# A change to a kernel

A Trainium2 kernel in Tile. Each change is traced through the code before it is run; then its result is given, and at the end why.

## The inputs

From the reference program:

~~~python
D_MODEL = 1024
BATCH = 1
SEQ = 256
DEPTH = 2
CHUNK = 64
EPS = 1e-6
CONV_CH = D_MODEL // 2
CONV_WIDTH = 31
GLA_HEADS = 4
GLA_DK = D_MODEL // 16
GLA_DV = D_MODEL // 8
GLA_GATE_RANK = 16
GLA_GATE_TAU = 16.0
FOX_HEADS = 16
FOX_HD = D_MODEL // FOX_HEADS
Q_BLOCK = 128
PEER_HEADS = 8
PEER_NKEYS = 128
PEER_N = PEER_NKEYS * PEER_NKEYS
PEER_QDIM = 256
PEER_TOPK = 16
PEER_TOKEN_BLOCK = 128
EVEN_IN = 2 * CONV_CH + 2 * GLA_HEADS * GLA_DK + 2 * GLA_HEADS * GLA_DV + GLA_GATE_RANK
ODD_IN = 3 * FOX_HEADS * FOX_HD + FOX_HEADS
DEPTH_2 = 1
N_Q_HEADS = 8
N_KV_HEADS = 2
HEAD_DIM = 64
Q_GROUP = N_Q_HEADS // N_KV_HEADS
ATT_WIDTH = N_Q_HEADS * HEAD_DIM
KV_WIDTH = N_KV_HEADS * HEAD_DIM
WINDOW = 128
ATT_BLOCK = 128
SGU_WIDTH = D_MODEL // 2
SGU_GROUPS = 8
SGU_GROUP_DIM = SGU_WIDTH // SGU_GROUPS
SGU_CHUNK = 128
N_BRANCHES = 2
IN_WIDTH = ATT_WIDTH + 2 * KV_WIDTH + 2 * SGU_WIDTH + N_BRANCHES * D_MODEL
D_FF = 256 * ((8 * D_MODEL // 3 + 255) // 256)
def setup_inputs(seed=0):
    out = dict(first_inputs(seed))
    for name, value in second_inputs(seed + 1).items():
        if name != "x":
            out[name + "_2"] = value
    return out
def setup_inputs(seed=0):
    import zlib
    import numpy as np
    out = dict(_drawn_inputs(seed))
    spreads = {}
    factors = {'ev_conv_ln_b': 4.533,
     'ev_gate_b': 2.918,
     'od_q_norm_g': 4.445,
     'od_k_norm_g': 4.658,
     'ffn_norm': 3.79,
     'q_norm_2': 8.0,
     'k_norm_2': 8.0,
     'sinks_2': 115.264,
     'sgu_norm_2': 5.371,
     'conv_b_2': 4.786,
     'b_s_2': 3.157,
     'ffn_norm_2': 2.836}
    for name, (base, spread) in spreads.items():
        noise = np.random.default_rng([zlib.crc32(name.encode()), seed]).standard_normal(out[name].shape)
        drawn = base * np.exp(spread * noise) if base else spread * noise
        out[name] = jnp.asarray(drawn.astype(out[name].dtype))
    for name, factor in factors.items():
        out[name] = (out[name] * factor).astype(out[name].dtype)
    return out
~~~

## The kernel

This version passes the check below. Parts that the changes do not touch are left out, as marked.

~~~python
from collections import deque
from contextlib import ExitStack
import numpy as np
import concourse.bass as bass
import concourse.tile as tile
from concourse import mybir
from concourse._compat import with_exitstack
F32 = mybir.dt.float32
F32R = mybir.dt.float32r
BF16 = mybir.dt.bfloat16
I32 = mybir.dt.int32
U32 = mybir.dt.uint32
AF = mybir.ActivationFunctionType
OP = mybir.AluOpType
AX = mybir.AxisListType
PSUM = bass.MemoryType.PSUM
P = 128
S = 256
D = 1024
KD = 8
EPS = 1e-6
NEG = -1e30
# ... lines 23 to 26 left out
NCH = 128
# ... lines 28 to 33 left out
def _cols(v):
    return np.asarray(v).reshape(-1, P).T
def _blk_t(w):
    c = w.shape[1] // P
    return w.reshape(KD, P, c, P).transpose(2, 1, 0, 3).reshape(c, P, KD * P)
def _layout_cols():
    names = [("ev_norm", 8), ("od_norm", 8), ("ffn0", 8), ("ffn1", 8), ("mix2", 8), ("ffn2", 8),
             ("convw", 4 * CONVW), ("convb", 4), ("lng", 4), ("lnb", 4), ("glag", 1),
             ("odq", 1), ("odk", 1), ("q2", 1), ("k2", 1), ("sinks", 8),
             ("cw2", 3 * NUP), ("cb2", NUP), ("fgb", 16)]
    off, at = {}, 0
# ... lines 45 to 49 left out
def _head_perm():
    order = []
    for i in range(4):
        for h in (i, i + 4):
            order.extend(range(h * 64, (h + 1) * 64))
    return np.array(order)
def _constants():
    i = np.arange(P)
    ident = np.eye(P, dtype=np.float32)
    ones = np.ones((P, P), np.float32)
    bd64 = (i[:, None] // 64 == i[None, :] // 64).astype(np.float32)
    upper = (i[:, None] <= i[None, :]).astype(np.float32)
    tri64 = upper * bd64 / 16.0
    iota = np.broadcast_to(i.astype(np.float32), (P, P))
    causal = np.where(i[:, None] >= i[None, :], 0.0, NEG).astype(np.float32)
    lm = []
    for half in LEVELS:
        blk = i // (2 * half)
        second = (i // half) % 2
        lm.append(((blk[:, None] == blk[None, :]) & (second[:, None] == 0) & (second[None, :] == 1)))
    lm.append(i[:, None] == i[None, :])
    lmask = np.stack(lm, 1).astype(np.float32).reshape(P, 7 * P)
    qi = i[:, None]
    kj = np.arange(2 * P)[None, :]
    dist = qi + P - kj
    valid = (dist >= 0) & (dist < P)
    slopes = np.exp2(-8.0 * (np.arange(8, dtype=np.float32) + 1.0) / 8)
# ... lines 77 to 88 stand in the diff
    for a in range(16):
        for b in range(16):
            if (a + 1) * (b + 1) <= 16:
                out.append((a, b))
    return out
assert len(_pairs()) == NCAND
def host_layout(v):
    v = {k: np.asarray(x) for k, x in v.items()}
    o = dict(_constants())
    o["xT"] = v["x"][0].reshape(S, KD, P).transpose(2, 1, 0)
    def rep(a, n):
        return np.broadcast_to(np.asarray(a).reshape(1, -1), (P, n))
    two = lambda a: np.concatenate([a, a]).reshape(P, 1)
    parts = {
        "ev_norm": _cols(v["ev_norm_mix"][0]), "od_norm": _cols(v["od_norm_mix"][0]),
        "ffn0": _cols(v["ffn_norm"][0]), "ffn1": _cols(v["ffn_norm"][1]),
        "mix2": _cols(v["mix_norm_2"][0]), "ffn2": _cols(v["ffn_norm_2"][0]),
        "convw": v["ev_conv_w"][0].reshape(CONVW, 4, P).transpose(2, 1, 0).reshape(P, 4 * CONVW),
        "convb": _cols(v["ev_conv_b"][0]), "lng": _cols(v["ev_conv_ln_g"][0]),
        "lnb": _cols(v["ev_conv_ln_b"][0]), "glag": _cols(v["ev_gla_norm_g"][0]),
        "odq": two(v["od_q_norm_g"][0]), "odk": two(v["od_k_norm_g"][0]),
        "q2": two(v["q_norm_2"][0]), "k2": two(v["k_norm_2"][0]),
        "sinks": rep(v["sinks_2"][0], 8),
        "cw2": v["conv_w_2"][0].reshape(3, NUP, P).transpose(2, 1, 0).reshape(P, 3 * NUP),
        "cb2": _cols(v["conv_b_2"][0]), "fgb": rep(v["od_fgate_b"][0], 16),
    }
    o["colp"] = np.concatenate([parts[n] for n in COLS], 1)
    o["gw2"] = np.concatenate([v["ev_gate_w2"][0], v["ev_gate_b"]], 0)
    o["sgug"] = rep(v["sgu_norm_2"][0], 512)
    o["wsT"] = v["w_s_2"][0].transpose(2, 0, 1).reshape(P, 8 * P)
    o["bs"] = v["b_s_2"][0].reshape(1, 8 * P)
    w = v["ev_w_in"][0]
    o["glrw"] = w[:, 2560:2576].reshape(KD, P, 16).transpose(1, 0, 2).reshape(P, KD * 16)
    nat = lambda m: m.reshape(4, 2, P, 512).transpose(0, 2, 1, 3).reshape(4, P, D)
    aval, agate = _blk_t(w[:, 0:512]), _blk_t(w[:, 512:1024])
    inter = np.stack([aval, agate], 1).reshape(8, P, D)
    o["s_even"] = np.concatenate([
        inter, _blk_t(w[:, 1280:1536]), _blk_t(w[:, 1024:1280]), nat(w[:, 1536:2048]),
        _blk_t(w[:, 2048:2560]), _blk_t(v["ev_w_out"][0])])
# ... lines 128 to 134 stand in the diff
        o[f"keys{l}"] = v["peer_keys"][l].reshape(16, P, P).transpose(2, 0, 1).reshape(P, 16 * P)
        o[f"s_u{l}"] = v["peer_u"][l].reshape(P, P, KD, P).transpose(1, 3, 2, 0).reshape(NCH, P, D)
        o[f"s_v{l}"] = v["peer_v"][l].reshape(P, P, D).transpose(1, 0, 2)
    w = v["w_in_2"][0]
    hp = _head_perm()
# ... lines 140 to 147 stand in the diff
    o["s_down"] = (v["w_down_2"][0].reshape(NFF, P, KD, P).transpose(2, 0, 1, 3)
                   .reshape(NFF, 8, P, P).transpose(0, 2, 1, 3).reshape(NFF, P, D))
    return {k: np.ascontiguousarray(x) for k, x in o.items()}
STREAM = [("s_even", 28), ("s_wq0", 16), ("s_u0", NCH), ("s_v0", NCH), ("s_odd", 32), ("s_wq1", 16),
          ("s_u1", NCH), ("s_v1", NCH), ("s_mix2", 46), ("s_up", NUP), ("s_down", NFF)]
class Background:
    def __init__(self):
        self.q = deque()
        self.credit = 0.0
    def add(self, gen):
        self.q.append(gen)
    def _one(self):
        try:
            return next(self.q[0])
        except StopIteration:
            self.q.popleft()
            return 0.0
    def run(self, ns):
        if not self.q:
# ... lines 167 to 169 left out
        while self.q and self.credit > 0:
            self.credit -= self._one()
    def drain(self):
        while self.q:
            self._one()
        self.credit = 0.0
class Flow:
    def __init__(self):
        self.active = []
    def add(self, gen):
        self.active.append(gen)
    def step(self):
        self.active = [g for g in self.active if next(g, self) is not self]
    def drain(self):
        while self.active:
            self.step()
class Stream:
    def __init__(self, nc, pool, aps, raw, parts, look):
        self.nc, self.pool, self.aps = nc, pool, aps
        self.raw_n, self.parts_n, self.look = raw, parts, look
        self.raws, self.split = deque(), deque()
        self.i_dma = self.i_split = self.i_use = 0
        self.n = len(aps)
    def _dma(self):
        t = self.pool.tile([P, D], F32, tag="w_raw", name="w_raw", bufs=self.raw_n)
        self.nc.sync.dma_start(t, self.aps[self.i_dma])
        self.raws.append(t)
        self.i_dma += 1
    def _split(self):
        nc = self.nc
        while self.i_dma < min(self.n, self.i_split + self.raw_n):
            self._dma()
        raw = self.raws.popleft()
        hi = self.pool.tile([P, D], F32R, tag="w_hi", name="w_hi", bufs=self.parts_n)
        lo = self.pool.tile([P, D], F32R, tag="w_lo", name="w_lo", bufs=self.parts_n)
        nc.scalar.activation(hi, raw, AF.Copy)
        nc.vector.tensor_sub(lo, raw, hi.bitcast(F32))
        self.split.append((hi, lo))
        self.i_split += 1
    def prime(self):
        while self.i_split < min(self.n, self.i_use + self.look):
            self._split()
    def get(self, held=0):
        self.i_use += 1
        while self.i_split < min(self.n, self.i_use + min(self.look, self.parts_n - 1 - held)):
# ... lines 215 to 217 left out
def body(ctx: ExitStack, tc: tile.TileContext, a, out, phases=(0, 6)):
    nc = tc.nc
    ctx.enter_context(tc.manual_schedule())
    base = ctx.enter_context(tc.tile_pool(name="base", bufs=1))
    ring = ctx.enter_context(tc.tile_pool(name="ring", bufs=1))
    psum = ctx.enter_context(tc.tile_pool(name="psum", bufs=1, space=PSUM))
    def pj(name="pj"):
        return psum.tile([P, 512], F32, tag="pj", name=name, bufs=2)
    def pa(name="pa"):
        return psum.tile([P, 512], F32, tag="pa", name=name, bufs=2)
    def acc(i, name="acc"):
        return psum.tile([P, 512], F32, tag=f"acc{i}", name=f"{name}{i}")
# ... lines 230 to 232 left out
    epst = base.tile([P, 1], F32, name="epst")
# ... lines 234 to 239 left out
    ident, ones, bd64, upper, tri64, iota, causal = [cb[:, i * P:(i + 1) * P] for i in range(7)]
    def col(name, i=0, n=1):
        at, w = COLS[name]
        assert i + n <= w
        return cols[:, at + i:at + i + n]
# ... lines 245 to 250 left out
    flow = Flow()
    def mm(o, l, r, start, stop):
        nc.tensor.matmul(o, l, r, start=start, stop=stop, skip_group_check=True)
    def mm3(o, l, r, start, stop):
        mm(o, l[0], r[0], start, False)
        mm(o, l[0], r[1], False, False)
        mm(o, l[1], r[0], False, stop)
    def split_to(hi, lo, src):
        nc.scalar.activation(hi, src, AF.Copy)
        nc.vector.tensor_sub(lo, src, hi.bitcast(F32))
# ... lines 261 to 263 left out
    def preload(func):
        nc.scalar.activation(scr, epst, func)
    def bcast_rows(o, src):
        nc.tensor.transpose(o, src.to_broadcast([P, P]), ident)
    def norm_h(pool, gain, room=None):
        h = new_h(pool)
        if room is None:
            room = pool.tile([P, KD, S], F32, name="n_room")
        ps = pa("n_ps")
        for k in range(KD):
            nc.scalar.activation(room[:, k], xT[:, k], AF.Square)
            for tb in range(2):
                mm(ps[:, tb:tb + 1], room[:, k, tb * P:(tb + 1) * P], ones[:, 0:1], k + tb == 0, k == KD - 1)
        rs = base.tile([P, 2], F32, name="n_rs", tag="n_rs")
        nc.scalar.activation(rs, ps[:, 0:2], AF.Sqrt, bias=epst, scale=1.0 / D)
        nc.vector.reciprocal(rs, rs)
        rb = pa("n_rb")
        for tb in range(2):
            bcast_rows(rb[:, tb * P:(tb + 1) * P], rs[:, tb:tb + 1])
        if st.i_use == 0:
            st.prime()
        for k in range(KD + 1):
            if k < KD:
                nc.vector.scalar_tensor_tensor(room[:, k], xT[:, k], col(gain, k), rb[:, :S],
                                               op0=OP.mult, op1=OP.mult)
                nc.scalar.activation(h[0][:, k], room[:, k], AF.Copy)
            if k > 0:
                nc.vector.tensor_sub(h[1][:, k - 1], room[:, k - 1], h[0][:, k - 1].bitcast(F32))
        return h
    def proj_t(h, o, ks=tuple(range(KD)), w=None, w_off=0, first=True, last=True):
        if w is None:
            w = st.get()
        for k in ks:
            wk = [t[:, w_off + k * P:w_off + (k + 1) * P] for t in w]
            mm3(o, wk, [t[:, k] for t in h], first and k == ks[0], last and k == ks[-1])
    def out_proj(y, n0=0):
        for n in range(n0, KD):
            ps = pj("wo")
            proj_t(y, ps[:, :S])
            residual(n, ps[:, :S])
            if n == KD - 3:
                preload(AF.Sqrt)
# ... lines 306 to 309 left out
    def residual(n, ps):
        nc.vector.tensor_add(xT[:, n], xT[:, n], ps)
    def even():
        with ExitStack() as es:
            sp = es.enter_context(tc.tile_pool(name="ev", bufs=1))
            tp = es.enter_context(tc.tile_pool(name="ev_t", bufs=2))
# ... lines 316 to 322 left out
            f2 = lambda t: t.rearrange("p a b -> p (a b)")
# ... lines 324 to 331 left out
            vn = sp.tile([P, 2, 512], F32, name="vn")
# ... lines 333 to 339 left out
            def decays():
# ... lines 341 to 355 left out
                zab = tp.tile([P, 512], F32, name="zab", tag="t512")
# ... lines 357 to 408 left out
            flow.drain()
            def levels():
# ... lines 411 to 425 left out
                for half, z in zip(LEVELS, zs):
                    nb = 512 // (2 * half)
                    bb = f2(bT).rearrange("p (b t) -> p b t", t=2 * half)
# ... lines 429 to 455 left out
            flow.drain()
            def states():
                for c in range(3):
                    tb, r = divmod(c, 2)
                    ps = pa("s_ps")
                    for p in range(2):
                        for e in range(2):
                            hd = 2 * p + e
# ... lines 464 to 477 left out
            def inner(hd, tb):
                p, e = divmod(hd, 2)
                pr = slice(e * 64, (e + 1) * 64)
# ... lines 481 to 499 left out
            def head_norm(p):
                ps = pa("o_ps")
                sq = tp.tile([P, 512], F32, name="osq", tag="t512")
# ... lines 503 to 506 left out
                rs = tp.tile([P, 4], F32, name="ors", tag="ors")
# ... lines 508 to 510 left out
                rb = pa("rb")
# ... lines 512 to 522 left out
            def layer_norm():
# ... lines 524 to 535 left out
                sq = sp.tile([P, 4, S], F32, name="csq")
# ... lines 537 to 547 left out
                rb = pa("rs_b")
# ... lines 549 to 559 left out
            for hd in range(4):
# ... lines 561 to 565 left out
                if hd == 2:
                    bg.drain()
# ... lines 568 to 580 left out
            po = [pj("wo") for _ in range(2)]
# ... lines 582 to 584 left out
            flow.drain()
# ... lines 586 to 589 left out
    def peer(l):
        with ExitStack() as es:
            sp = es.enter_context(tc.tile_pool(name=f"pe{l}", bufs=1))
            tp = es.enter_context(tc.tile_pool(name=f"pe_t{l}", bufs=2))
            X = sp.tile([P, NCH, S], F32, name="X")
# ... lines 595 to 624 left out
            def topk(b, tb):
                e, hd = b % 2, b // 2
# ... lines 627 to 697 left out
            def gates():
# ... lines 699 to 718 left out
                def put(t0, g):
                    gt = g.rearrange("p (t c) -> p c t", t=GT)
                    c = done["c"]
                    if c > 0:
                        nc.vector.tensor_mul(X[:, 0:c, t0:t0 + GT], gt[:, 0:c], X[:, 0:c, t0:t0 + GT])
                    if c < NCH:
                        nc.vector.tensor_copy(X[:, c:NCH, t0:t0 + GT], gt[:, c:NCH])
# ... lines 726 to 728 left out
                for s in range(n + 2):
# ... lines 730 to 735 left out
                    yield G_COST
            def score(b):
                ps = pa("sc_ps")
                for tb in range(2):
                    mm(ps[:, tb * P:(tb + 1) * P], qT[:, b, tb * P:(tb + 1) * P], keys[:, b * P:(b + 1) * P],
                       tb == 0, tb == 1)
                nc.scalar.activation(sc[:, b].rearrange("p t n -> p (t n)"), ps[:, :S], AF.Copy)
                for tb in range(2):
                    bg.add(topk(b, tb))
            for b in range(16):
                ps = pj("pq")
                proj_t(h, ps[:, :S])
                nc.scalar.activation(qT[:, b], ps[:, :S], AF.Copy)
# ... lines 749 to 752 left out
            bg.add(route())
            bg.add(gates())
            for c in range(NCH):
                if c >= first_temp:
                    while len(bg.q) > 1:
                        bg._one()
                ps = pj("pu")
                proj_t(h, ps[:, :S])
                td = done["t"]
                if td < S:
                    nc.scalar.activation(X[:, c, td:], ps[:, td:S], AF.Gelu)
                if td > 0:
                    gl = tp.tile([P, S], F32, name="gl", tag="gl")
                    nc.scalar.activation(gl[:, :td], ps[:, :td], AF.Gelu)
                    nc.vector.tensor_mul(X[:, c, :td], X[:, c, :td], gl[:, :td])
                done["c"] = c + 1
                bg.run(U_SLACK)
            bg.drain()
            wq = deque()
            def wsplit(c):
                j = c % KD
                wh, wl = h[0][:, j:j + 2], h[1][:, j:j + 2]
                split_to(wh.rearrange("p a b -> p (a b)"), wl.rearrange("p a b -> p (a b)"),
                         X[:, c:c + 2].rearrange("p a b -> p (a b)"))
                wq.append((wh, wl))
            va = [acc(i, "pv") for i in range(4)]
            wsplit(0)
            for c in range(NCH):
                if c % 2 == 0:
                    if c + 2 < NCH:
                        wsplit(c + 2)
                    wcur = wq.popleft()
                vb = st.get()
                for db in range(KD):
                    mm3(va[db // 2][:, (db % 2) * S:(db % 2 + 1) * S], [t[:, db * P:(db + 1) * P] for t in vb],
                        [t[:, c % 2] for t in wcur], c == 0 and db % 2 == 0, c == NCH - 1)
# ... lines 789 to 906 stand in the diff
            wsT = sp.tile([P, 8, P], F32, name="wsT")
# ... lines 908 to 924 stand in the diff
                    mm3(ps[:, tb * P:(tb + 1) * P], [t[:, k, tb * P:(tb + 1) * P] for t in h],
# ... lines 926 to 932 stand in the diff
                    k = 2 * j + kk
# ... lines 934 to 1025 stand in the diff
                for j in range(4):
                    w = st.get()
                    for r in range(2):
                        n = 2 * j + r
                        ps = pj("o_ps")
                        proj_t(y, ps[:, :S], (0, 1, 2, 3), w=w, w_off=r * 512)
                        if nm == "a":
                            nc.vector.tensor_mul(gt[:, n], gt[:, n], ps[:, :S])
                        else:
# ... lines 1035 to 1044 stand in the diff
            tp = es.enter_context(tc.tile_pool(name="ml_t", bufs=2))
            h = norm_h(sp, "ffn2")
            m = (sp.tile([P, NFF, S], F32R, name="m_hi"), sp.tile([P, NFF, S], F32R, name="m_lo"))
            def conv(ps, b):
                z = tp.tile([P, S], F32, name="z", tag="z", bufs=4)
                w = lambda j: col("cw2", 3 * b + j)
                nc.scalar.activation(z, ps[:, :S], AF.Identity, scale=w(2), bias=col("cb2", b))
                for j in (1, 0):
                    s = 2 - j
                    nc.vector.scalar_tensor_tensor(z[:, s:], ps[:, :S - s], w(j), z[:, s:], op0=OP.mult, op1=OP.add)
                return z
            for i in range(NFF):
                zz = []
                for e in range(2):
                    ps = pj("up")
                    proj_t(h, ps[:, :S])
                    zz.append(conv(ps, i + e * NFF))
                sg = tp.tile([P, S], F32, name="sg", tag="sg")
                nc.scalar.activation(sg, zz[0], AF.Silu)
                nc.vector.tensor_mul(sg, sg, zz[1])
                split_to(m[0][:, i], m[1][:, i], sg)
            w = None
            for n in range(KD):
                ps = pj("dn")
                for i in range(NFF):
# ... lines 1070 to 1072 left out
                    mm3(ps[:, :S], [t[:, (f % 8) * P:(f % 8 + 1) * P] for t in w], [t[:, i] for t in m],
                        i == 0, i == NFF - 1)
                residual(n, ps[:, :S])
                nc.sync.dma_start(out[:, n], xT[:, n])
    steps = [even, lambda: peer(0), odd, lambda: peer(1), mix2, mlp]
# ... lines 1078 to 1081 left out
def kernel(**inputs):
    import concourse.bacc as bacc
    from concourse.bass_utils import run_bass_kernel_spmd
    arrays = host_layout(inputs)
    nc = bacc.Bacc("TRN2", target_bir_lowering=False, num_devices=1)
    aps = {k: nc.dram_tensor(f"in_{k}", x.shape, F32, kind="ExternalInput").ap() for k, x in arrays.items()}
# ... lines 1088 to 1090 left out
    r = run_bass_kernel_spmd(nc, [{f"in_{k}": x for k, x in arrays.items()}], core_ids=[0])
    y = r.results[0]["out_xT"]
    return np.ascontiguousarray(y.transpose(2, 1, 0).reshape(1, S, D))
~~~

## The check

Each version is built for the chip and then run in the instruction-level simulator with its race detector on. The run must end, and the outputs must be finite and agree with the reference within bounds. A version can fail by a data race, a semaphore race, a deadlock, NaN or inf, wrong values, a read of memory that it has not written, or a refusal by the build. The simulator fills memory that was never written with NaN and refuses most reads of bytes that still belong to an earlier tile. Tile gives a tile its slot at its first write; tiles of one tag take their slots in the order in which the code first writes them, while other ready work may be reordered; a deadlock over slots is found when the kernel is built.

## Change 1, to the kernel above

~~~diff
--- before.py
+++ after.py
@@ -77,12 +77,12 @@
     alibi = np.where(valid[:, None, :], -slopes[None, :, None] * dist[:, None, :].astype(np.float32), NEG)
     sel = np.zeros((P, 16, P), np.float32)
     for h in range(16):
-        sel[h, h, :] = 1.0
+        sel[h, h, :] = sel[32 + h, h, :] = 1.0
     return {
         "c_base": np.concatenate([ident, ones, bd64, upper, tri64, iota, causal], 1).astype(np.float32),
         "c_lmask": lmask,
         "c_alibi": alibi.astype(np.float32).reshape(P, 8 * 2 * P),
-        "c_sel": sel[:16].reshape(16, 16 * P),
+        "c_sel": sel.reshape(P, 16 * P),
     }
 def _pairs():
     out = []
@@ -128,7 +128,8 @@
     w = v["od_w_in"][0]
     o["fzw"] = w[:, 3072:3088].reshape(KD, P, 16).transpose(1, 0, 2).reshape(P, KD * 16)
     o["s_odd"] = np.concatenate([
-        w[:, 2048:3072].reshape(KD, P, D), _blk_t(w[:, 0:1024]), _blk_t(w[:, 1024:2048]),
+        w[:, 2048:3072].reshape(KD, P, D),
+        np.stack([_blk_t(w[:, 0:1024]), _blk_t(w[:, 1024:2048])], 1).reshape(16, P, D),
         _blk_t(v["od_w_out"][0])])
     for l in range(2):
         o[f"s_wq{l}"] = _blk_t(v["peer_wq"][l])
@@ -140,8 +141,8 @@
     half = lambda m: m.reshape(4, P, 4, 2, P).transpose(2, 1, 3, 0, 4).reshape(4, P, D)
     ga, gb = _blk_t(w[:, 1792:2816]), _blk_t(w[:, 2816:3840])
     o["s_mix2"] = np.concatenate([
-        _blk_t(w[:, 512:640]), _blk_t(w[:, 640:768]), nat(w[:, 1280:1792]), _blk_t(w[:, 0:512][:, hp]),
-        _blk_t(w[:, 768:1280]), ga, gb,
+        _blk_t(w[:, 512:640]), _blk_t(w[:, 640:768]), nat(w[:, 1280:1792]), _blk_t(w[:, 768:1280]),
+        _blk_t(w[:, 0:512][:, hp]), ga, gb,
         half(v["w_oa_2"][0][hp]), half(v["w_ob_2"][0]), _blk_t(v["w_out_2"][0])])
     up = _blk_t(v["w_up_2"][0])
     o["s_up"] = np.stack([up[:NFF], up[NFF:]], 1).reshape(NUP, P, D)
@@ -789,118 +790,205 @@
             for i in range(4):
                 nc.vector.tensor_add(xT[:, 2 * i:2 * i + 2].rearrange("p a b -> p (a b)"),
                                      xT[:, 2 * i:2 * i + 2].rearrange("p a b -> p (a b)"), va[i])
+    def rms_heads(qk, sq, items, gains, tp):
+        n = len(items)
+        ps = pa("qn_ps")
+        ind = bd64[:, 0:P:64]
+        for i, b in enumerate(items):
+            for tb in range(2):
+                j = 4 * i + 2 * tb
+                mm(ps[:, j:j + 2], sq[:, b, tb * P:(tb + 1) * P], ind, i + tb == 0, True)
+        rs = tp.tile([P, 4 * n], F32, name="qn_rs", tag="qn_rs")
+        nc.scalar.activation(rs, ps[:, :4 * n], AF.Sqrt, bias=epst, scale=1.0 / 64)
+        nc.vector.reciprocal(rs, rs)
+        rx = tp.tile([P, 4 * n, 64], F32, name="qn_rx", tag="qn_rx")
+        nc.scalar.activation(rx, rs.unsqueeze(2).to_broadcast([P, 4 * n, 64]), AF.Copy)
+        yield
+        for i0 in range(0, n, 2):
+            m = min(2, n - i0)
+            rb = pa("qn_rb")
+            for i in range(i0, i0 + m):
+                for tb in range(2):
+                    j = 4 * i + 2 * tb
+                    nc.tensor.transpose(rb[:, ((i - i0) * 2 + tb) * P:((i - i0) * 2 + tb + 1) * P],
+                                        rx[:, j:j + 2].rearrange("p a b -> p (a b)"), ident)
+            for i in range(i0, i0 + m):
+                b = items[i]
+                nc.vector.scalar_tensor_tensor(qk[:, b], qk[:, b], gains[i], rb[:, (i - i0) * S:(i - i0 + 1) * S],
+                                               op0=OP.mult, op1=OP.mult)
+            yield
+    def head_chain(tp, q, k, bias, shift, sink, v, po, last):
+        lg = acc(head_chain.n % 2, "lg")
+        head_chain.n += 1
+        lt = [lg[:, 0:P], lg[:, P:P + S]]
+        for tb in range(2):
+            n = (tb + 1) * P
+            mm(lt[tb], q[:, tb * P:n], k[:, 0:n], tb == 0, False)
+            bias(lt[tb], tb)
+        yield
+        mx = tp.tile([P, 6], F32, name="mx", tag="mx", bufs=6)
+        pb = tp.tile([P, 3, P], F32, name="pb", tag="pb", bufs=4)
+        pbt = [pb[:, 0], pb[:, 1:3].rearrange("p a b -> p (a b)")]
+        for tb in range(2):
+            m = mx[:, tb:tb + 1]
+            if sink is None:
+                nc.vector.tensor_reduce(m, lt[tb], axis=AX.X, op=OP.max, negate=True)
+                nc.vector.tensor_scalar(m, m, shift[tb], shift[tb], op0=OP.subtract, op1=OP.add)
+            else:
+                nc.vector.tensor_reduce(m, lt[tb], axis=AX.X, op=OP.max)
+                nc.vector.tensor_scalar(m, m, sink, -1.0, op0=OP.max, op1=OP.mult)
+        for tb in range(2):
+            nc.scalar.activation(pbt[tb], lt[tb], AF.Exp, bias=mx[:, tb:tb + 1], accum_out=mx[:, 2 + tb:3 + tb])
+        if sink is not None:
+            nc.scalar.activation(mx[:, 4:6], mx[:, 0:2], AF.Exp, bias=sink)
+        yield
+        if sink is not None:
+            nc.vector.tensor_add(mx[:, 2:4], mx[:, 2:4], mx[:, 4:6])
+        nc.vector.reciprocal(mx[:, 2:4], mx[:, 2:4])
+        for tb in range(2):
+            nc.vector.tensor_scalar(pbt[tb], pbt[tb], mx[:, 2 + tb:3 + tb], None, op0=OP.mult)
+        yield
+        pt = pa("pt")
+        for j in range(3):
+            nc.tensor.transpose(pt[:, j * P:(j + 1) * P], pb[:, j], ident)
+        yield
+        pts = tp.tile([P, 3, P], F32, name="pts", tag="pts", bufs=3)
+        nc.scalar.activation(pts.rearrange("p a b -> p (a b)"), pt[:, :3 * P], AF.Copy)
+        yield
+        o = po()
+        mm(o[:, 0:P], v[:, 0], pts[:, 0], True, True)
+        mm(o[:, P:S], v[:, 0], pts[:, 1], False, False)
+        mm(o[:, P:S], v[:, 1], pts[:, 2], False, True)
+        yield
+        if last is not None:
+            last()
+    head_chain.n = 0
+    def bf16_masks(sp):
+        identb = sp.tile([P, P], BF16, name="identb")
+        causalb = sp.tile([P, P], BF16, name="causalb")
+        nc.vector.tensor_copy(identb, ident)
+        nc.vector.tensor_copy(causalb, causal)
+        return identb, causalb
+    def pair_chains(b, heads, tp, qk, kb, y, bias, shift, sink, vcol, vn):
+        box = {}
+        out = []
+        for e, hd in enumerate(heads):
+            pr = slice(e * 64, (e + 1) * 64)
+            def po(e=e, pr=pr):
+                if e == 0:
+                    box["po"] = acc(2 + b % 2, "po")
+                return box["po"][pr]
+            def last():
+                split_to(y[0][:, b], y[1][:, b], box["po"][:, :S])
+            out.append(head_chain(tp, qk[pr, b], qk[pr, kb], bias(hd), shift(hd), sink(hd),
+                                  vn[:, :, vcol(hd):vcol(hd) + 64], po, last if e else None))
+        return out
     def odd():
         with ExitStack() as es:
             sp = es.enter_context(tc.tile_pool(name="od", bufs=1))
             tp = es.enter_context(tc.tile_pool(name="od_t", bufs=2))
-            h = norm_h(sp, "od_norm")
             fw = sp.tile([P, KD * 16], F32, name="fzw")
             nc.gpsimd.dma_start(fw, a["fzw"])
-            sel = sp.tile([16, 16, P], F32, name="sel")
-            nc.gpsimd.dma_start(sel, a["c_sel"].rearrange("p (h t) -> p h t", h=16))
-            fws = (sp.tile([P, KD * 16], F32R, name="fws_h"), sp.tile([P, KD * 16], F32R, name="fws_l"))
-            split_to(fws[0], fws[1], fw)
-            ps = pa("fz_ps")
-            for tb in range(2):
-                for k in range(KD):
-                    mm3(ps[:, tb * 16:(tb + 1) * 16], [t[:, k, tb * P:(tb + 1) * P] for t in h],
-                        [t[:, k * 16:(k + 1) * 16] for t in fws], tb == 0 and k == 0, k == KD - 1)
-            z = sp.tile([P, 2, 16], F32, name="fz")
-            for tb in range(2):
-                nc.vector.tensor_add(z[:, tb], ps[:, tb * 16:(tb + 1) * 16], col("fgb", 0, 16))
-            zab = sp.tile([P, 2, 16], F32, name="fzab")
-            nc.scalar.activation(zab, z, AF.Abs)
-            nc.scalar.activation(zab, zab, AF.Exp, scale=-1.0)
-            nc.scalar.activation(zab, zab, AF.Ln, bias=1.0)
-            lf = sp.tile([P, 2, 16], F32, name="lf")
+            self32 = sp.tile([P, 16, P], F32, name="sel32")
+            nc.gpsimd.dma_start(self32, a["c_sel"].rearrange("p (h t) -> p h t", h=16))
+            h = norm_h(sp, "od_norm")
             f2 = lambda t: t.rearrange("p a b -> p (a b)")
-            nc.vector.scalar_tensor_tensor(f2(lf), f2(z), 0.0, f2(zab), op0=OP.min, op1=OP.subtract)
+            identb, causalb = bf16_masks(sp)
+            cq = sp.tile([P, 2, 16], F32, name="cq")
+            nck = sp.tile([P, S], F32R, name="nck")
+            sel = sp.tile([P, 16, P], F32R, name="sel")
+            vn = sp.tile([P, 2, D], F32, name="vn")
+            gq = sp.tile([P, 1], F32, name="gq")
+            nc.vector.tensor_scalar(gq, col("odq"), 0.125, None, op0=OP.mult)
+            def forget():
+                fws = (sp.tile([P, KD * 16], F32R, name="fws_h"), sp.tile([P, KD * 16], F32R, name="fws_l"))
+                split_to(fws[0], fws[1], fw)
+                yield
+                ps = pa("fz_ps")
+                for tb in range(2):
+                    for k in range(KD):
+                        mm3(ps[:, tb * 16:(tb + 1) * 16], [t[:, k, tb * P:(tb + 1) * P] for t in h],
+                            [t[:, k * 16:(k + 1) * 16] for t in fws], tb == 0 and k == 0, k == KD - 1)
+                yield
+                z = sp.tile([P, 2, 16], F32, name="fz")
+                for tb in range(2):
+                    nc.vector.tensor_add(z[:, tb], ps[:, tb * 16:(tb + 1) * 16], col("fgb", 0, 16))
+                zab = sp.tile([P, 2, 16], F32, name="fzab")
+                nc.scalar.activation(zab, z, AF.Abs)
+                nc.scalar.activation(zab, zab, AF.Exp, scale=-1.0)
+                nc.scalar.activation(zab, zab, AF.Ln, bias=1.0)
+                preload(AF.Sqrt)
+                lf = sp.tile([P, 2, 16], F32, name="lf")
+                nc.vector.scalar_tensor_tensor(f2(lf), f2(z), 0.0, f2(zab), op0=OP.min, op1=OP.subtract)
+                nc.scalar.activation(f2(sel), f2(self32), AF.Copy)
+                nc.scalar.activation(nck, self32[:, 0:2].rearrange("p a b -> p (a b)"), AF.Copy, scale=0.0)
+                yield
+                ps = pa("c_ps")
+                mm(ps[:, 0:16], upper, lf[:, 0], True, True)
+                mm(ps[:, 16:32], ones, lf[:, 0], False, False)
+                mm(ps[:, 16:32], upper, lf[:, 1], False, True)
+                mm(ps[0:16, 64:64 + P], lf[:, 0], upper, False, True)
+                mm(ps[0:16, 64 + P:64 + S], lf[:, 0], ones, False, False)
+                mm(ps[0:16, 64 + P:64 + S], lf[:, 1], upper, False, True)
+                yield
+                nc.vector.tensor_copy(f2(cq), ps[:, 0:32])
+                ck = sp.tile([16, S], F32, name="ck")
+                nc.vector.tensor_scalar(ck, ps[0:16, 64:64 + S], -1.0, None, op0=OP.mult)
+                nc.scalar.activation(nck[0:16], ck, AF.Copy)
+                yield
+                nc.vector.tensor_sub(nck[32:48], ck, nck[0:16].bitcast(F32))
+                yield
+            flow.add(forget())
             va = [acc(i, "va") for i in range(4)]
-            vn = sp.tile([P, 2, D], F32, name="vn")
             for k in range(KD):
                 w = st.get()
                 for tb in range(2):
                     hk = [t[:, k, tb * P:(tb + 1) * P] for t in h]
                     for n in range(2):
                         mm3(va[tb * 2 + n], hk, [t[:, n * 512:(n + 1) * 512] for t in w], k == 0, k == KD - 1)
+                flow.step()
             for tb in range(2):
                 for n in range(2):
                     nc.scalar.activation(vn[:, tb, n * 512:(n + 1) * 512], va[tb * 2 + n], AF.Copy)
-            ps = pa("c_ps")
-            mm(ps[:, 0:16], upper, lf[:, 0], True, True)
-            mm(ps[:, 16:32], ones, lf[:, 0], False, False)
-            mm(ps[:, 16:32], upper, lf[:, 1], False, True)
-            mm(ps[0:16, 64:64 + P], lf[:, 0], upper, False, True)
-            mm(ps[0:16, 64 + P:64 + S], lf[:, 0], ones, False, False)
-            mm(ps[0:16, 64 + P:64 + S], lf[:, 1], upper, False, True)
-            cq = sp.tile([P, 2, 16], F32, name="cq")
-            nc.vector.tensor_copy(f2(cq), ps[:, 0:32])
-            nck = sp.tile([16, S], F32, name="nck")
-            nc.vector.tensor_scalar(nck, ps[0:16, 64:64 + S], -1.0, None, op0=OP.mult)
+            flow.drain()
             qk = sp.tile([P, 16, S], F32, name="qk")
             sq = sp.tile([P, 16, S], F32, name="qk_sq")
-            for b in range(16):
-                ps = pj("qk_ps")
-                proj_t(h, ps[:, :S])
-                nc.vector.tensor_copy(qk[:, b], ps[:, :S])
-                nc.scalar.activation(sq[:, b], qk[:, b], AF.Square)
-            for b in range(0, 16, 2):
-                ps = pa("qn_ps")
-                mm(ps, bd64, sq[:, b:b + 2].rearrange("p a b -> p (a b)"), True, True)
-                nc.scalar.activation(sq[:, b:b + 2].rearrange("p a b -> p (a b)"), ps, AF.Sqrt,
-                                     bias=epst, scale=1.0 / 64)
-            nc.vector.reciprocal(sq, sq)
-            for b in range(16):
-                nc.vector.scalar_tensor_tensor(qk[:, b], qk[:, b], col("odq" if b < 8 else "odk"), sq[:, b],
-                                               op0=OP.mult, op1=OP.mult)
-            nc.vector.tensor_scalar(qk[:, 0:8], qk[:, 0:8], 0.125, None, op0=OP.mult)
             y = (sp.tile([P, KD, S], F32R, name="y_hi"), sp.tile([P, KD, S], F32R, name="y_lo"))
+            def bias(hd):
+                def add(lt, tb):
+                    n = (tb + 1) * P
+                    mm(lt, sel[:, hd], nck[:, 0:n], False, False)
+                    mm(lt[:, tb * P:n], identb, causalb, False, True)
+                return add
+            pending = deque()
+            def quad(b):
+                yield from rms_heads(qk, sq, [b, 8 + b, b + 1, 9 + b], [gq, col("odk"), gq, col("odk")], tp)
+                preload(AF.Exp)
+                for bb in (b, b + 1):
+                    pending.extend(pair_chains(bb, (2 * bb, 2 * bb + 1), tp, qk, 8 + bb, y, bias,
+                                               lambda hd: [cq[:, tb, hd:hd + 1] for tb in range(2)],
+                                               lambda hd: None, lambda hd: hd * 64, vn))
+            def advance():
+                if pending:
+                    flow.add(pending.popleft())
+                flow.step()
             for b in range(8):
-                po = acc(2 + b % 2, "po")
-                for e in range(2):
-                    hd = 2 * b + e
-                    pr = slice(e * 64, (e + 1) * 64)
-                    lg = acc(e, "lg")
-                    lt = [lg[:, 0:P], lg[:, P:P + S]]
-                    for tb in range(2):
-                        n = (tb + 1) * P
-                        mm(lt[tb], qk[pr, b, tb * P:(tb + 1) * P], qk[pr, 8 + b, 0:n], tb == 0, False)
-                        mm(lt[tb], sel[:, hd], nck[:, 0:n], False, False)
-                        mm(lt[tb][:, tb * P:n], ident, causal, False, True)
-                    mx = tp.tile([P, 4], F32, name="mx", tag="mx", bufs=4)
-                    pb = tp.tile([P, 3, P], F32, name="pb", tag="pb", bufs=3)
-                    for tb in range(2):
-                        n = (tb + 1) * P
-                        pbt = pb[:, 0] if tb == 0 else pb[:, 1:3].rearrange("p a b -> p (a b)")
-                        nc.vector.tensor_reduce(mx[:, tb:tb + 1], lt[tb], axis=AX.X, op=OP.max, negate=True)
-                        nc.vector.tensor_scalar(mx[:, tb:tb + 1], mx[:, tb:tb + 1], cq[:, tb, hd:hd + 1],
-                                                cq[:, tb, hd:hd + 1], op0=OP.subtract, op1=OP.add)
-                        nc.scalar.activation(pbt, lt[tb], AF.Exp, bias=mx[:, tb:tb + 1],
-                                             accum_out=mx[:, 2 + tb:3 + tb])
-                    nc.vector.reciprocal(mx[:, 2:4], mx[:, 2:4])
-                    for tb in range(2):
-                        pbt = pb[:, 0] if tb == 0 else pb[:, 1:3].rearrange("p a b -> p (a b)")
-                        nc.vector.tensor_scalar(pbt, pbt, mx[:, 2 + tb:3 + tb], None, op0=OP.mult)
-                    pt = pa("pt")
-                    for j in range(3):
-                        nc.tensor.transpose(pt[:, j * P:(j + 1) * P], pb[:, j], ident)
-                    pts = tp.tile([P, 3, P], F32, name="pts", tag="pts", bufs=3)
-                    nc.vector.tensor_copy(pts.rearrange("p a b -> p (a b)"), pt[:, :3 * P])
-                    hv = slice(hd * 64, (hd + 1) * 64)
-                    mm(po[pr, 0:P], vn[:, 0, hv], pts[:, 0], True, True)
-                    mm(po[pr, P:S], vn[:, 0, hv], pts[:, 1], False, False)
-                    mm(po[pr, P:S], vn[:, 1, hv], pts[:, 2], False, True)
-                split_to(y[0][:, b], y[1][:, b], po[:, :S])
-            for n in range(KD):
-                ps = pj("wo")
-                proj_t(y, ps[:, :S])
-                residual(n, ps[:, :S])
+                for bb in (b, 8 + b):
+                    ps = pj("qk_ps")
+                    proj_t(h, ps[:, :S])
+                    nc.vector.tensor_copy(qk[:, bb], ps[:, :S])
+                    nc.scalar.activation(sq[:, bb], ps[:, :S], AF.Square)
+                    advance()
+                if b % 2:
+                    flow.add(quad(b - 1))
+            while pending or flow.active:
+                advance()
+            out_proj(y)
     def mix2():
         with ExitStack() as es:
             sp = es.enter_context(tc.tile_pool(name="m2", bufs=1))
             tp = es.enter_context(tc.tile_pool(name="m2_t", bufs=2))
-            h = norm_h(sp, "mix2")
-            alibi = sp.tile([P, 8, S], F32, name="alibi")
+            alibi = sp.tile([P, 8, S], BF16, name="alibi")
             nc.gpsimd.dma_start(alibi, a["c_alibi"].rearrange("p (h t) -> p h t", h=8))
             sgug = sp.tile([P, 512], F32, name="sgug")
             nc.gpsimd.dma_start(sgug, a["sgug"])
@@ -908,17 +996,25 @@
             nc.gpsimd.dma_start(wsT, a["wsT"].rearrange("p (g t) -> p g t", g=8))
             bs = sp.tile([1, 8, P], F32, name="bs")
             nc.gpsimd.dma_start(bs, a["bs"].rearrange("p (g t) -> p g t", g=8))
-            for g in range(8):
-                nc.vector.tensor_mul(wsT[:, g], wsT[:, g], upper)
+            h = norm_h(sp, "mix2")
+            identb, _ = bf16_masks(sp)
+            gq = sp.tile([P, 1], F32, name="gq")
+            nc.vector.tensor_scalar(gq, col("q2"), 0.125, None, op0=OP.mult)
             f2 = lambda t: t.rearrange("p a b -> p (a b)")
             qk = sp.tile([P, 5, S], F32, name="qk")
             sq = sp.tile([P, 5, S], F32, name="qk_sq")
+            vn = sp.tile([P, 2, P], F32, name="vn")
+            sv = sp.tile([P, 2, 512], F32, name="sv")
+            su = sp.tile([P, 4, S], F32, name="su")
+            ya = (sp.tile([P, 4, S], F32R, name="ya_hi"), sp.tile([P, 4, S], F32R, name="ya_lo"))
+            yg = (sp.tile([P, 4, S], F32R, name="yg_hi"), sp.tile([P, 4, S], F32R, name="yg_lo"))
+            def qk_out(b, ps):
+                nc.vector.tensor_copy(qk[:, b], ps[:, :S])
+                nc.scalar.activation(sq[:, b], ps[:, :S], AF.Square)
             ps = pj("k_ps")
             proj_t(h, ps[:, :S])
-            nc.vector.tensor_copy(qk[:, 4], ps[:, :S])
-            nc.scalar.activation(sq[:, 4], qk[:, 4], AF.Square)
+            qk_out(4, ps)
             w = st.get()
-            vn = sp.tile([P, 2, P], F32, name="vn")
             ps = pj("v_ps")
             for tb in range(2):
                 for k in range(KD):
@@ -926,7 +1022,6 @@
                         [t[:, k * P:(k + 1) * P] for t in w], tb == 0 and k == 0, k == KD - 1)
             nc.scalar.activation(f2(vn), ps[:, :S], AF.Copy)
             va = [acc(0, "va"), acc(1, "va")]
-            sv = sp.tile([P, 2, 512], F32, name="sv")
             for j in range(4):
                 w = st.get()
                 for kk in range(2):
@@ -934,92 +1029,69 @@
                     for tb in range(2):
                         hk = [t[:, k, tb * P:(tb + 1) * P] for t in h]
                         mm3(va[tb], hk, [t[:, kk * 512:(kk + 1) * 512] for t in w], k == 0, k == KD - 1)
-            for b in range(4):
-                ps = pj("q_ps")
-                proj_t(h, ps[:, :S])
-                nc.vector.tensor_copy(qk[:, b], ps[:, :S])
-                nc.scalar.activation(sq[:, b], qk[:, b], AF.Square)
+                nc.vector.tensor_mul(wsT[:, 2 * j:2 * j + 2], wsT[:, 2 * j:2 * j + 2],
+                                     upper.unsqueeze(1).to_broadcast([P, 2, P]))
             for tb in range(2):
                 nc.scalar.activation(sv[:, tb], va[tb], AF.Gelu_apprx_tanh)
-            su = sp.tile([P, 4, S], F32, name="su")
             for b in range(4):
                 ps = pj("su_ps")
                 proj_t(h, ps[:, :S])
                 nc.scalar.activation(su[:, b], ps[:, :S], AF.Gelu_apprx_tanh)
-            ssq = sp.tile([P, 2], F32, name="ssq")
-            for tb in range(2):
-                t = tp.tile([P, 512], F32, name="svsq", tag="t512")
-                nc.scalar.activation(t, sv[:, tb], AF.Square, accum_out=ssq[:, tb:tb + 1])
-            nc.scalar.activation(ssq, ssq, AF.Sqrt, bias=epst, scale=1.0 / 512)
-            for b0, n in ((0, 2), (2, 2), (4, 1)):
-                ps = pa("qn_ps")
-                mm(ps[:, :n * S], bd64, f2(sq[:, b0:b0 + n]), True, True)
-                nc.scalar.activation(f2(sq[:, b0:b0 + n]), ps[:, :n * S], AF.Sqrt, bias=epst, scale=1.0 / 64)
-            nc.vector.reciprocal(sq, sq)
-            for b in range(5):
-                nc.vector.scalar_tensor_tensor(qk[:, b], qk[:, b], col("q2" if b < 4 else "k2"), sq[:, b],
-                                               op0=OP.mult, op1=OP.mult)
-            nc.vector.tensor_scalar(qk[:, 0:4], qk[:, 0:4], 0.125, None, op0=OP.mult)
-            nc.vector.reciprocal(ssq, ssq)
-            for tb in range(2):
-                nc.vector.scalar_tensor_tensor(sv[:, tb], sv[:, tb], ssq[:, tb:tb + 1], sgug,
-                                               op0=OP.mult, op1=OP.mult)
-            ya = (sp.tile([P, 4, S], F32R, name="ya_hi"), sp.tile([P, 4, S], F32R, name="ya_lo"))
-            yg = (sp.tile([P, 4, S], F32R, name="yg_hi"), sp.tile([P, 4, S], F32R, name="yg_lo"))
-            ys = sp.tile([P, 4, S], F32, name="ys")
-            for p in range(4):
-                ps = pa("mx_ps")
-                for e in range(2):
-                    g = 2 * p + e
-                    o = ps[e * 64:(e + 1) * 64]
-                    for tb in range(2):
-                        mm(o[:, tb * P:(tb + 1) * P], sv[:, tb, g * 64:(g + 1) * 64], wsT[:, g], tb == 0, False)
-                        mm(o[:, tb * P:(tb + 1) * P], ones[0:1, 0:64], bs[:, g], False, True)
-                nc.vector.tensor_mul(ys[:, p], ps[:, :S], su[:, p])
-                split_to(yg[0][:, p], yg[1][:, p], ys[:, p])
-            def attend(b):
-                po = acc(2 + b % 2, "po")
-                for e in range(2):
-                    hd = b + 4 * e
-                    pr = slice(e * 64, (e + 1) * 64)
-                    lg = acc(e, "lg")
-                    lt = [lg[:, 0:P], lg[:, P:P + S]]
-                    for tb in range(2):
-                        n = (tb + 1) * P
-                        mm(lt[tb], qk[pr, b, tb * P:(tb + 1) * P], qk[pr, 4, 0:n], tb == 0, False)
-                        mm(lt[tb], ident, alibi[:, hd, S - n:S], False, True)
-                    mx = tp.tile([P, 6], F32, name="mx", tag="mx", bufs=4)
-                    pb = tp.tile([P, 3, P], F32, name="pb", tag="pb", bufs=3)
-                    for tb in range(2):
-                        pbt = pb[:, 0] if tb == 0 else pb[:, 1:3].rearrange("p a b -> p (a b)")
-                        nc.vector.tensor_reduce(mx[:, tb:tb + 1], lt[tb], axis=AX.X, op=OP.max)
-                        nc.vector.tensor_scalar(mx[:, tb:tb + 1], mx[:, tb:tb + 1], col("sinks", hd), -1.0,
-                                                op0=OP.max, op1=OP.mult)
-                        nc.scalar.activation(pbt, lt[tb], AF.Exp, bias=mx[:, tb:tb + 1],
-                                             accum_out=mx[:, 2 + tb:3 + tb])
-                        nc.scalar.activation(mx[:, 4 + tb:5 + tb], mx[:, tb:tb + 1], AF.Exp, bias=col("sinks", hd))
-                    nc.vector.tensor_add(mx[:, 2:4], mx[:, 2:4], mx[:, 4:6])
-                    nc.vector.reciprocal(mx[:, 2:4], mx[:, 2:4])
-                    for tb in range(2):
-                        pbt = pb[:, 0] if tb == 0 else pb[:, 1:3].rearrange("p a b -> p (a b)")
-                        nc.vector.tensor_scalar(pbt, pbt, mx[:, 2 + tb:3 + tb], None, op0=OP.mult)
-                    pt = pa("pt")
-                    for j in range(3):
-                        nc.tensor.transpose(pt[:, j * P:(j + 1) * P], pb[:, j], ident)
-                    pts = tp.tile([P, 3, P], F32, name="pts", tag="pts", bufs=3)
-                    nc.vector.tensor_copy(pts.rearrange("p a b -> p (a b)"), pt[:, :3 * P])
-                    hv = slice(e * 64, (e + 1) * 64)
-                    mm(po[pr, 0:P], vn[:, 0, hv], pts[:, 0], True, True)
-                    mm(po[pr, P:S], vn[:, 0, hv], pts[:, 1], False, False)
-                    mm(po[pr, P:S], vn[:, 1, hv], pts[:, 2], False, True)
-                split_to(ya[0][:, b], ya[1][:, b], po[:, :S])
+            preload(AF.Sqrt)
+            def spatial():
+                ssq = sp.tile([P, 2], F32, name="ssq")
+                for tb in range(2):
+                    t = tp.tile([P, 512], F32, name="svsq", tag="t512")
+                    nc.scalar.activation(t, sv[:, tb], AF.Square, accum_out=ssq[:, tb:tb + 1])
+                nc.scalar.activation(ssq, ssq, AF.Sqrt, bias=epst, scale=1.0 / 512)
+                nc.vector.reciprocal(ssq, ssq)
+                yield
+                for tb in range(2):
+                    nc.vector.scalar_tensor_tensor(sv[:, tb], sv[:, tb], ssq[:, tb:tb + 1], sgug,
+                                                   op0=OP.mult, op1=OP.mult)
+                    yield
+                for p in range(4):
+                    ps = pa("mx_ps")
+                    for e in range(2):
+                        g = 2 * p + e
+                        o = ps[e * 64:(e + 1) * 64]
+                        for tb in range(2):
+                            mm(o[:, tb * P:(tb + 1) * P], sv[:, tb, g * 64:(g + 1) * 64], wsT[:, g], tb == 0, False)
+                            mm(o[:, tb * P:(tb + 1) * P], ones[0:1, 0:64], bs[:, g], False, True)
+                    nc.vector.tensor_mul(su[:, p], ps[:, :S], su[:, p])
+                    nc.scalar.activation(yg[0][:, p], su[:, p], AF.Copy)
+                    yield
+                    nc.vector.tensor_sub(yg[1][:, p], su[:, p], yg[0][:, p].bitcast(F32))
+                    yield
+            for b in range(4):
+                ps = pj("q_ps")
+                proj_t(h, ps[:, :S])
+                qk_out(b, ps)
+            def bias(hd):
+                def add(lt, tb):
+                    mm(lt, identb, alibi[:, hd, S - (tb + 1) * P:S], False, True)
+                return add
+            pending = deque()
+            def queue():
+                yield from rms_heads(qk, sq, [4, 0, 1, 2, 3], [col("k2"), gq, gq, gq, gq], tp)
+                preload(AF.Exp)
+                for b in range(4):
+                    pending.extend(pair_chains(b, (b, b + 4), tp, qk, 4, ya, bias, lambda hd: None,
+                                               lambda hd: col("sinks", hd), lambda hd: (hd // 4) * 64, vn))
+            def advance():
+                if pending:
+                    flow.add(pending.popleft())
+                flow.step()
+            flow.add(spatial())
+            flow.add(queue())
             gt = sp.tile([P, 16, S], F32, name="gt")
             for b in range(16):
                 ps = pj("g_ps")
                 proj_t(h, ps[:, :S])
                 nc.vector.tensor_copy(gt[:, b], ps[:, :S])
-                if b % 4 == 3:
-                    attend(b // 4)
+                advance()
+            while pending or flow.active:
+                advance()
             for i in range(4):
                 nc.scalar.activation(f2(gt[:, 4 * i:4 * i + 4]), f2(gt[:, 4 * i:4 * i + 4]), AF.Sigmoid)
             for nm, y in (("a", ya), ("b", yg)):
@@ -1035,10 +1107,7 @@
                             nc.vector.tensor_mul(gt[:, 8 + n], gt[:, 8 + n], ps[:, :S])
                             nc.vector.tensor_add(gt[:, n], gt[:, n], gt[:, 8 + n])
                             split_to(h[0][:, n], h[1][:, n], gt[:, n])
-            for n in range(KD):
-                ps = pj("wo")
-                proj_t(h, ps[:, :S])
-                residual(n, ps[:, :S])
+            out_proj(h)
     def mlp():
         with ExitStack() as es:
             sp = es.enter_context(tc.tile_pool(name="ml", bufs=1))
~~~

### Trace

1. The diff, in order.
 - `c_sel`: [16, 2048] becomes [128, 2048], with ones also in row 32+h.
 - `s_odd`: q and k blocks are interleaved. `s_mix2`: the 768:1280 blocks now precede the q blocks.
 - New helpers: `rms_heads` (tag pa; `qn_rs`, `qn_rx`), `head_chain` (acc0/acc1 as `lg`, pa as `pt`, tags mx, pb, pts), `bf16_masks`, and `pair_chains` (acc2/acc3 as `po`).
 - `odd`: the forget path becomes a generator, `sel` and `nck` become F32R, and attention runs as staggered generators on `flow`.
 - `mix2`: `alibi` is BF16, masking of `wsT` moves, and `spatial` and `queue` are generators. Both blocks end in `out_proj`.

2. Do stream consumers match the new orders? In `odd`, 8 v blocks are taken, then `for bb in (b, 8 + b)`. `np.stack([q, k], 1).reshape(16, P, D)` gives q0,k0,q1,k1,…,q7,k7, the same order. In `mix2` the gets are k, v, 4 sv, 4 `su`, 4 `q`, 16 gates; the host order is 512:640, 640:768, nat, 768:1280, q, ga, gb. Both match; counts stay 32 and 46.

3. Does the new key bias give the old values? `nck` is first zeroed on all 128 partitions by Copy with `scale=0.0` from finite `self32` of 2·128 = 256 columns. Rows 0:16 then get rounded `ck`, and rows 32:48 get `ck - nck[0:16]`. `sel[:, hd]` has ones only in rows hd and 32+hd, so the product is hi+lo for head hd. Rows 16:31 and 48:127 are zeros rather than unwritten bytes. The subtraction has both SBUF inputs at partition 0 and output at 32; the Trainium skill's VectorE page ties its hang to two inputs in different quadrants, so this one is outside the case.

4. Are the BF16 operands legal and exact? `alibi` is loaded from F32 DRAM by `nc.gpsimd.dma_start`; the Trainium skill's DMA page puts casts on GpSimd, the queue used. Slopes are 2^-1 to 2^-8 and valid distances are at most 127, seven bits, exact in bf16. NEG = -1e30 remains finite, and identity zeros times it give 0. Output is still fp32 PSUM.

5. `rms_heads`, first trip in `odd`: items [0, 8, 1, 9], n = 4. `ind = bd64[:, 0:P:64]` is [128, 2], one column per head half. Matmul (i, tb) writes columns j = 4i+2tb and j+1, last 14:16. Only the first has start; it clears the bank's bits on all four quadrants, so later disjoint columns overwrite. `rs` reads 16 columns, all written. `rx[:, j:j+2]` is 128 wide; its transpose puts head p//64 on partition p, matching `qk`. For n = 5 the columns end at 20, and the last `rb` has m = 1, both tb halves written before the 256-column read. `gq` carries the former 0.125.

6. Are q/k squares ready? `flow.add(quad(b - 1))` comes at odd b, after blocks b-1, 8+b-1, b and 8+b have been written. In `mix2`, `queue` is added after k and all four q blocks. Closed.

7. `lg` accumulation: tb=0 starts at columns 0:128, clearing the bank; its bias adds. tb=1 writes 128:384 without start onto clear bits, then its biases add. Exp reads exactly those columns. In `odd` the causal matmul covers only the diagonal block, as required.

8. Can the two pa slots deadlock? `pt` is written at a chain's 4th step and read at its 5th, so another generator may allocate between. One chain is added per `advance`, so only one reaches `pt` in a step, and the older chain reads before the next writes.
 In `odd`, a quad allocates one pa tile on each of its first three steps and none on its 4th; each is read in the step that writes it. Quads enter every 4 advances, so at most one such tile falls between a `pt` and its read.
 In `mix2`, `queue` ends at advance 5 and chain 0 enters at 6, with `pt` at 9. `spatial` writes `mx_ps` at advances 4, 6, 8 and 10; at 10 it is one tile, read there, then chain 0 reads `pt`. Two live slots suffice, even under strict rotation.

9. acc0/acc1: chain n writes `lg` at step t and reads last at t+1; chain n+2 writes at t+2. The counter alternates globally, starting at 0, and the last `va` reads are emitted earlier. `po`: e=0 writes at t+5, e=1 at t+6, `last` reads at t+7; the same tag returns at t+9. `box["po"]` exists before e=1 uses it because e=0 is always a step ahead. Starts clear only the 64-partition half's quadrants, leaving the other half intact.

10. SBUF rotation: `pb` lives over steps 2 to 4, three live tiles against 4; `mx` over steps 2 to 3, against 6; `pts` over steps 5 to 6, against 3. `qn_rx` lives three steps in a four-step cadence, against 2. No first write waits on a later-emitted reader.

11. Does the forget path finish in time? It takes seven steps and k = 0..7 provides eight; `flow.drain()` follows. `fz_ps` and `c_ps` cross one yield each with no other pa user there. `cq`, `nck` and `sel` are written before any chain is created.

12. `mix2` remainder: `wsT` pairs 0:2 to 6:8 are all masked before `spatial` starts. `sv` is normalised at its steps 2 and 3, before the first `mx_ps`. `su[:, p]` is multiplied in place with one PSUM input, then split across a yield into `yg`. Sink exponentials come from `mx[:, 0:2]` after both columns exist; columns 4:6 are read only when a sink exists. `while pending or flow.active` finishes `ya` before projection.

13. Space: `odd` tiles total roughly 120 KiB and `mix2` about 115, while `peer` alone holds X at 128 KiB plus h and others, so the phase peak does not move here. `out_proj` runs all eight blocks and adds only a Sqrt preload.

14. No fault stands. The riskiest new access is `pt` held across a yield on a two-slot tag; one chain per `advance`, with `flow.add(pending.popleft())`, closes it. Residual doubt lies in builder acceptance of broadcast and mixed-dtype operands. The forecast is a pass.

Verdict before the run: it passes the check (chance of passing: 82 in 100).

### Result

The version passed the check.

## Why change 1 passed

A near version failed with a data race:

~~~text
PsumBankConflict: PSUM bank conflict (core 0): PE WRITE(lg1_12732) and the earlier PE WRITE(lg1_12732) both use PSUM bank 7, partitions 0-31, and nothing orders them: the earlier instruction is PE instruction #8165 and engine PE is only synchronized with PE instructions through #8128. PSUM collision: two Tensor Engine matmuls from different row tiles (stationary operands at SBUF partitions 64 and 0, tiling mode 64x128) write the same PSUM bank quadrant (partitions 0-127 and 0-127) without ordering. The PE array runs different row tiles of one tiling mode concurrently; on trn2 this is NRT error 1004 (PSUM_COLLISION) at 4 or more fp32 columns per matmul and silently wrong sums at 1-2 columns.
[cut]
~~~

From that version to this one:

~~~diff
--- before.py
+++ after.py
@@ -76,5 +76,5 @@
     slopes = np.exp2(-8.0 * (np.arange(8, dtype=np.float32) + 1.0) / 8)
     alibi = np.where(valid[:, None, :], -slopes[None, :, None] * dist[:, None, :].astype(np.float32), NEG)
-    sel = np.zeros((48, 16, P), np.float32)
+    sel = np.zeros((P, 16, P), np.float32)
     for h in range(16):
         sel[h, h, :] = sel[32 + h, h, :] = 1.0
@@ -83,5 +83,5 @@
         "c_lmask": lmask,
         "c_alibi": alibi.astype(np.float32).reshape(P, 8 * 2 * P),
-        "c_sel": sel.reshape(48, 16 * P),
+        "c_sel": sel.reshape(P, 16 * P),
     }
 def _pairs():
@@ -129,5 +129,6 @@
     o["fzw"] = w[:, 3072:3088].reshape(KD, P, 16).transpose(1, 0, 2).reshape(P, KD * 16)
     o["s_odd"] = np.concatenate([
-        w[:, 2048:3072].reshape(KD, P, D), _blk_t(w[:, 0:1024]), _blk_t(w[:, 1024:2048]),
+        w[:, 2048:3072].reshape(KD, P, D),
+        np.stack([_blk_t(w[:, 0:1024]), _blk_t(w[:, 1024:2048])], 1).reshape(16, P, D),
         _blk_t(v["od_w_out"][0])])
     for l in range(2):
@@ -889,5 +890,5 @@
             fw = sp.tile([P, KD * 16], F32, name="fzw")
             nc.gpsimd.dma_start(fw, a["fzw"])
-            self32 = sp.tile([48, 16, P], F32, name="sel32")
+            self32 = sp.tile([P, 16, P], F32, name="sel32")
             nc.gpsimd.dma_start(self32, a["c_sel"].rearrange("p (h t) -> p h t", h=16))
             h = norm_h(sp, "od_norm")
@@ -895,6 +896,6 @@
             identb, causalb = bf16_masks(sp)
             cq = sp.tile([P, 2, 16], F32, name="cq")
-            nck = sp.tile([48, S], F32R, name="nck")
-            sel = sp.tile([48, 16, P], F32R, name="sel")
+            nck = sp.tile([P, S], F32R, name="nck")
+            sel = sp.tile([P, 16, P], F32R, name="sel")
             vn = sp.tile([P, 2, D], F32, name="vn")
             gq = sp.tile([P, 1], F32, name="gq")
~~~

The fragile place is `mm(lt, sel[:, hd], nck[:, 0:n], False, False)`, which accumulates into the same `lg` bank as the preceding `q` by `k` matmul. For e=1 that earlier matmul has its operands at `pr` = partitions 64 to 127, a 64-row tile.

The near version's `sel` and `nck` had 48 partitions from 0. The message reports stationary operands at partitions 64 and 0, both in mode 64x128, writing `lg1`. It names no code lines, but among the matmuls that write `lg` for e=1 only `q` by `k` has its stationary operand at partition 64, and only the `sel` matmul has a partial one at partition 0 (`identb` fills all 128), so these two are the pair. It hit `lg1`: the counter gives odd chains, e=1, that bank, while for e=0 both operands start at 0.

`sel = sp.tile([P, 16, P], F32R, name="sel")`, with `nck` and `c_sel` also at 128, makes the bias matmul use the whole array, so no second row tile of that mode remains. The added rows contribute 0: `nck` is cleared by Copy with `scale=0.0`, and `sel` is 0 there. The diff also interleaves the q and k blocks of `s_odd`. That has no part in the race: it matches the host order to the consumer `for bb in (b, 8 + b)`, which the diff leaves alone, so the near version also took its weights in the wrong order.

The rule comes from the message and from the Trainium skill's PSUM page: different row tiles of one tiling mode must not write one bank quadrant together. The earlier kernel passed with a 16-partition `sel`; by inference that was a 32-row tile, another mode. Chip behaviour was not run.

The trace in hindsight. The forecast was right, but the trace never asked about row tiles, the risk the near version met. Step 7 checked the flags and columns of the `lg` matmuls, and step 3 checked that the padding rows are zero, without seeing why 128 partitions matter. Step 14 instead called `pt` the riskiest access.

The recounts agree, among them 46 blocks in `s_mix2`, seven steps in the forget path, and `pt` written at step 4 and read at step 5.

The pass settles, for build and simulator, the doubt about broadcast and mixed-dtype operands. In step 13 the claim that the phase peak does not move rested partly on left-out lines.

To carry over. When matmuls with different contraction partitions accumulate in one PSUM bank, work out each one's row tile and tiling mode: a 48-row operand at partition 0 beside a 64-row operand at partition 64 collided, while zero-padding it to 128 rows passed.
